# A change to a kernel

A Trainium2 kernel in raw Bass. Each change is traced through the code before it is run; then its result is given, and at the end why.

## The inputs

From the reference program:

~~~python
D_MODEL = 2048
BATCH = 1
SEQ = 256
DEPTH = 1
HEAD_DIM = 64
MIX_WIDTH = D_MODEL
SWA_WIDTH = 3 * MIX_WIDTH // 8
SWA_HEADS = SWA_WIDTH // HEAD_DIM
SWA_KV_HEADS = SWA_HEADS // 3
SWA_GROUP = SWA_HEADS // SWA_KV_HEADS
WINDOW = 128
SWA_BLOCK = 128
REL_BUCKETS = 32
REL_MAX_DIST = 128
GLA_WIDTH = 3 * MIX_WIDTH // 8
GLA_HEADS = 4
GLA_DV = GLA_WIDTH // GLA_HEADS
GLA_DK = GLA_DV // 2
GLA_LOWRANK = 16
GLA_CHUNK = 64
GATE_NORMALIZER = 16.0
GATE_LOG_MIN = -1.0
SB_WIDTH = MIX_WIDTH - SWA_WIDTH - GLA_WIDTH
SB_HEADS = SB_WIDTH // HEAD_DIM
SB_BLOCK = 128
D_FF = 4 * D_MODEL
RMS_EPS = 1e-6
NEG_INF = -1e30
PROJ_SIZES = (
    SWA_WIDTH, SWA_KV_HEADS * HEAD_DIM, SWA_KV_HEADS * HEAD_DIM,
    GLA_HEADS * GLA_DK, GLA_HEADS * GLA_DK, GLA_WIDTH, GLA_WIDTH, GLA_LOWRANK,
    SB_WIDTH, SB_WIDTH, SB_WIDTH,
)
PROJ_WIDTH = sum(PROJ_SIZES)
CTX_LEN = 256
GRID_W = 64
N_MIXERS = 3
MIXER_NA = 0
MIXER_GMLP = 1
MIXER_CONV = 2
NA_HEADS = 16
WIN_H = 8
WIN_W = 16
def setup_inputs(seed=0):
    out = dict(first_inputs(seed))
    for name, value in second_inputs(seed + 1).items():
        if name != "x":
            out[name + "_2"] = value
    return out
def setup_inputs(seed=0):
    import zlib
    import numpy as np
    out = dict(_drawn_inputs(seed))
    spreads = {}
    factors = {'swa_sinks': 4.052,
     'gla_gate_b': 4.154,
     'gla_norm': 3.685,
     'sb_out_norm': 2.789,
     'norm_mix_g_2': 8.0,
     'b_ada_2': 3.089,
     'na_q_g_2': 8.0,
     'na_k_g_2': 8.0,
     'na_rpb_2': 8.0,
     'ffn_conv_b_2': 27.274,
     'norm_ffn_g_2': 5.202}
    for name, (base, spread) in spreads.items():
        noise = np.random.default_rng([zlib.crc32(name.encode()), seed]).standard_normal(out[name].shape)
        drawn = base * np.exp(spread * noise) if base else spread * noise
        out[name] = __import__('jax').numpy.asarray(drawn.astype(out[name].dtype))
    for name, factor in factors.items():
        out[name] = (out[name] * factor).astype(out[name].dtype)
    return out
~~~

## The kernel

This version passes the check below. Parts that the changes do not touch are left out, as marked.

~~~python
import math
from contextlib import ExitStack, contextmanager
import numpy as np
import concourse.bass as bass
from concourse import mybir
F32 = mybir.dt.float32
F32R = mybir.dt.float32r
ACT = mybir.ActivationFunctionType
ALU = mybir.AluOpType
AXX = mybir.AxisListType.X
P = 128
S = 256
RT = S // P
D = 2048
# ... lines 15 to 17 left out
DK, DV, LR, CH = 96, 192, 16, 64
SB_W = 512
NH, NHD = 16, 128
GRID, WIN_W = 64, 16
# ... lines 22 to 26 left out
TAIL_W = 384
ADA_N = 8
# ... lines 29 to 41 stand in the diff
U_WO = U_NA + 12 * 8
U_FFN = U_WO + 8 * 4
# ... lines 44 to 65 left out
    first = np.clip(qc - WIN_W // 2, 0, GRID - WIN_W)
# ... lines 67 to 79 left out
NCOLS = C_CONV + 4 * 2 * FC
NROWS_DMA = 2 + 8 + 8
AHEAD = 2
NA_SCALE = float(NHD) ** -0.5
# ... lines 84 to 90 stand in the diff
    def mark(self, ins):
        ins.then_inc(self.sem, 1)
        self.n += 1
    def wait(self, back=0):
# ... lines 95 to 98 left out
    def done(self, ins):
        self.mark(ins)
        self.wait()
# ... lines 102 to 105 left out
        at = self.n
# ... lines 107 to 112 left out
def program(nc, t, out):
    ctx = ExitStack()
    with ctx:
# ... lines 116 to 123 left out
        ahi, alo = act2[:, 0], act2[:, 1]
        both = act2.rearrange("p h k t -> p h (k t)")
# ... lines 126 to 132 left out
        cols = sb("cols", [P, NCOLS])
        mods = sb("mods", [P, 96])
# ... lines 135 to 138 left out
        ps = ctx.enter_context(nc.psum_tensor("ps", [P, 8, 512], F32))
        G = [ps[:, 0:2, :], ps[:, 2:4, :]]
        Gf = [g.rearrange("p a b -> p (a b)") for g in G]
        X = [ps[:, 4 + b, :] for b in range(4)]
# ... lines 143 to 156 left out
        ident, ones = C("ident"), C("ones")
# ... lines 158 to 163 left out
        gq, gk = area(6144, 4, S), area(7168, 4, S)
# ... lines 165 to 168 left out
        g1, g2, g3 = (area(11520 + 1024 * i, 4, S) for i in range(3))
# ... lines 170 to 184 left out
        oT = area(0, NH, S)
# ... lines 186 to 193 left out
        ada2 = area(11520, 2, 4, TAIL_W)
        acc2 = area(14592, TAIL_W)
        gb = area(14976, D)
        gdiag = area(4096, D)
        gdiag2, gb2 = area(9472, D), area(11520, D)
# ... lines 199 to 209 left out
        acc3 = sb("acc3", [P, TAIL_W])
        tabp = acc3[:, 0:P]
        dec = sb("dec", [P, 16])
        nst = sb("nst", [P, 48])
# ... lines 214 to 220 stand in the diff
        unit_used = sem("unit_used")
        drained = [sem("drained0"), sem("drained1")]
# ... lines 223 to 229 left out
        ss_a, rstd_ok, turned, a_hi, a_lo = (sem(n) for n in ("ss_a", "rstd_ok", "turned", "a_hi", "a_lo"))
# ... lines 231 to 235 left out
        gla = {n: sem("gla_" + n) for n in ("gate", "l", "b", "eb", "ki", "d", "ke", "turn", "kend", "sc",
                                            "scm", "intra", "ic", "ds", "st", "inter", "add")}
        sbs = {n: sem("sb_" + n) for n in ("z", "l", "p", "c", "arg", "w", "o", "out")}
        mix_a, mix_v = sem("mix_a"), sem("mix_v")
# ... lines 240 to 246 left out
        ada_in = [sem(f"ada_in{i}") for i in range(4)]
        ada_done, ada_mm, ada_col = sem("ada_done"), sem("ada_mm"), sem("ada_col")
        tab_ok, tab_out, e_in, nf_in, ctx_in = (sem(n) for n in
            ("tab_ok", "tab_out", "e_in", "nf_in", "ctx_in"))
# ... lines 251 to 253 left out
        n_eh, n_s, n_t, n_nm, n_p, n_pn, n_tr, n_pt, n_o, n_oc = (sem("na_" + n) for n in
            ("bias", "scores", "logits", "max", "exp", "probs", "turned", "pt", "pv", "out"))
        n_sq, n_nsum, n_rs, n_norm = (sem("na_" + n) for n in ("sq", "nsum", "rs", "norm"))
        gb_mm, gb_ok, gb_rd = sem("gb_mm"), sem("gb_ok"), sem("gb_rd")
# ... lines 258 to 268 left out
        def plan(m, part, n):
            PLAN.setdefault(m, []).append((part, n))
# ... lines 271 to 273 left out
        for c in range(4):
            for i, part in ((0, "sb_a"), (2, "sb_b"), (3, "sb_c")):
                plan(51 + 3 * c + i, part, c)
        plan(52, "norm_a", 0)
# ... lines 278 to 288 stand in the diff
                if not (isinstance(u0, int) and u0 + j < RING):
                    sp.wait_ge(lo_done, u0 + (j - RING + 1))
                sp.dma_start(dst, src).then_inc(raw_full[j % RING], 16)
            def wide(u0, j, w, src, kk=2):
                dst = raw[:, j % RING, :].rearrange("p (k n) -> p k n", n=512)[:, 0:kk, 0:w]
# ... lines 294 to 299 left out
            for n, (name, c0, w) in enumerate(PANELS_IN):
                for j in range(8):
                    u = 8 * n + j
                    if name == "BV0":
# ... lines 304 to 306 left out
                        sp.dma_start(dst[:, :, 0:LR], w_in[:, 2 * j:2 * j + 2, 3584:3600]).then_inc(lr_ok[j % RING], 16)
# ... lines 308 to 311 left out
                    if u == 2:
# ... lines 313 to 324 stand in the diff
                cs = slice(512 * n, 512 * n + 512) if isinstance(n, int) else bass.ds(n * 512, 512)
                wide(n * 8 + U_OUT, j, 512, w_o[:, k:k + 2, cs])
# ... lines 327 to 381 left out
        def _(pool):
# ... lines 383 to 400 left out
            pool.dma_start(colrow[0:4, 2, 0:DK], t["gla_gate_b"][0].rearrange("(k n) -> k n", n=DK)).then_inc(rows_in, 16)
# ... lines 402 to 404 left out
                    .then_inc(rows_in, 16)
# ... lines 406 to 411 stand in the diff
            pool.dma_start(bias_dram, bass.AP(bias_row.tensor, 0, [[0, P], [1, 12 * S]])).then_inc(ft_out, 16)
# ... lines 413 to 417 left out
            own.done(pool.tensor_copy(bm[:, :, 0:P], bm[:, :, P:S]))
# ... lines 419 to 426 stand in the diff
                pool.dma_start(x[:, :, cs], t["x"].rearrange("b (r p) d -> p (b r) d", p=P)[:, :, cs]).then_inc(x_again, 16)
            wa = t["w_ada_2"][0].rearrange("(k p) n -> p k n", p=P)
            def ada_load(s, e, wait=True):
                if wait:
                    pool.wait_ge(ada_done, s * 8 + (e - 3))
# ... lines 432 to 442 left out
            def turn(e, off):
                n = (3, 4, 5).index(e)
                for at in range(8):
                    pool.wait_ge(a_hi, TURN_AT[e] + 2 * at + 2)
                    pool.wait_ge(a_f, KC * n + 2 * at + 2)
                    k = slice(2 * at, 2 * at + 2)
                    pool.tensor_tensor(alo[:, k, off:off + S], turned_f[:, at % 2],
                                       ahi[:, k, off:off + S].bitcast(F32), ALU.subtract).then_inc(a_lo, 2)
            def turn_lo(e, at):
# ... lines 452 to 458 left out
                else:
                    ks = slice(2 * at, 2 * at + 2)
                    pool.tensor_tensor(alo[:, ks, S:2 * S], turned_f[:, at % 2], ahi[:, ks, S:2 * S].bitcast(F32), ALU.subtract)\
                        .then_inc(a_lo, 2)
# ... lines 463 to 466 left out
# ... lines 467 to 491 stand in the diff
# ... lines 492 to 500 left out
            def split(u0, j, w=1024, extra=None):
                s = j % RING
                act.wait_ge(raw_full[s], u0 * 4 + 16 * (j // RING + 1))
                if extra:
                    act.wait_ge(*extra)
                if not (isinstance(u0, int) and u0 + j < RING):
                    act.wait_ge(unit_used, u0 + (j - RING + 1))
                a, b = (v[:, s, :] for v in (whi, raw))
                if w < 1024:
                    a, b = (v.rearrange("p (k n) -> p k n", n=512)[:, 0:2, 0:w] for v in (a, b))
                act.activation(a, b, ACT.Copy).then_inc(hi_done, 1)
            def turn(e, off, gain, shift=None, order=range(8), at_=range(8)):
                for at in at_:
                    act.wait_ge(turned, 8 * e + at + 1)
                    for c in range(2):
                        k = 2 * order[at] + c
                        z = X[at % 4][:, c * S:c * S + S]
                        b = shift(k) if shift else 0.0
                        act.activation(ahi[:, k, off:off + S], z, ACT.Identity, scale=gain(k), bias=b).then_inc(a_hi, 1)
# ... lines 520 to 528 left out
# ... lines 529 to 538 stand in the diff
# ... lines 539 to 626 left out
            def finish_a(part, n):
                if part == "norm_a":
                    a, b, w = ((0, 2, SWA_W), (10, 12, SB_W), (2, 10, DV))[n]
                    act.wait_ge(mix_v, n + 1)
                    own.done(act.activation(mrs[:, a:b], mss[:, a:b], ACT.Ln, scale=1.0 / w, bias=EPS))
                    act.activation(mrs[:, a:b], mrs[:, a:b], ACT.Exp, scale=-0.5).then_inc(mix_a, 1)
                if part == "gate":
                    v = sg[:, :, 384 * n:384 * n + 384]
                    if n == 0:
                        act.wait_ge(mix_v, 3)
                    act.wait_ge(drained[n], (D0_IN, D1_IN)[n])
                    own.done(act.activation(v, br[:, :, 384 * n:384 * n + 384], ACT.Abs))
                    own.done(act.activation(v, v, ACT.Exp, scale=-1.0))
                    act.activation(v, v, ACT.Ln, bias=1.0).then_inc(mix_a, 1)
# ... lines 641 to 652 stand in the diff
                else:
                    split(8 * n, j)
                if m % 8 == 0 and m:
                    evac_in(m // 8 - 1)
                for part, s in PLAN.get(m, []):
                    if part == "gla":
                        gla_a(s)
                    else:
                        {"swa": swa, "sb_": sb_a}.get(part[:3], finish_a)(part, s)
# ... lines 662 to 668 stand in the diff
                    own.done(act.activation(area(3072, 512), x[:, r, 512 * n:512 * n + 512], ACT.Square,
# ... lines 670 to 676 stand in the diff
                        panel_squares(n - 1)
            turn(2, 0, g_mlp, at_=range(6, 8))
# ... lines 679 to 764 left out
# ... lines 765 to 778 stand in the diff
                    act.activation(pT[:, T % 2, :], X[2], ACT.Copy).then_inc(n_pt, 1)
            def inv_rms(i, r):
                v = nrs[:, 512 * (r % 2):512 * (r % 2) + 512]
                act.wait_ge(n_nsum, i * 3 + (r + 1))
                act.wait_ge(n_norm, i * 3 + ((1 if r == 2 else 0) + AHEAD))
# ... lines 784 to 813 left out
            def heads_hi(chunks):
                for c in chunks:
# ... lines 816 to 828 stand in the diff
                split(U_WO, j)
# ... lines 830 to 847 left out
            g_ffn, b_ffn = (lambda k: coefs[:, 32 + k:33 + k]), (lambda k: mods[:, 48 + k:49 + k])
# ... lines 849 to 852 left out
            turn(5, 0, g_ffn, b_ffn, at_=(2,))
# ... lines 854 to 860 stand in the diff
                act.activation(zz[q][:, 0:S * nc_].rearrange("p (c t) -> p c t", t=S), Z[q][:, 0:nc_, S:2 * S], ACT.Copy)                    .then_inc(z_half, 1)
            def conv_a(pair, q, nc_, summed):
                act.wait_ge(drained[q], summed)
                dst = (held, cvt)[q]
                act.wait_ge(f_h, pair * 3 + AHEAD)
# ... lines 866 to 880 left out
            def conv_pair(pair, n_local, u0, nc_, before, down):
                for j in range(6, 22):
# ... lines 883 to 887 left out
# ... lines 888 to 895 stand in the diff
                with act.Fori(0, 4) as n:
# ... lines 897 to 904 left out
        def _(dve):
# ... lines 906 to 908 left out
            def f(ap):
                return ap.bitcast(F32)
            def split(u0, j, w=1024):
                s = j % RING
                dve.wait_ge(hi_done, u0 + (j + 1))
                a, b, c = wlo[:, s, :], raw[:, s, :], f(whi[:, s, :])
                if w < 1024:
                    a, b, c = (v.rearrange("p (k n) -> p k n", n=512)[:, 0:2, 0:w] for v in (a, b, c))
                dve.tensor_tensor(a, b, c, ALU.subtract).then_inc(lo_done, 1)
            def turn(e, off, gain, shift=None, order=range(8), at_=range(8)):
                for at in at_:
                    dve.wait_ge(a_hi, TURN_AT[e] + 2 * at + 2)
                    if shift and (at >= 2 or e == 4):
                        dve.wait_ge(a_lo, TURN_AT[e] + 2 * at - 2)
                    for c in range(2):
                        k = 2 * order[at] + c
                        z = X[at % 4][:, c * S:c * S + S]
                        hi = f(ahi[:, k, off:off + S])
                        if shift:
                            dve.tensor_scalar(turned_f[:, at % 2, c, :], z, gain(k), shift(k), ALU.mult, ALU.add)\
                                .then_inc(a_f, 1)
                        else:
                            dve.scalar_tensor_tensor(out=alo[:, k, off:off + S], in0=z, scalar=gain(k), in1=hi,
                                                     op0=ALU.mult, op1=ALU.subtract).then_inc(a_lo, 1)
# ... lines 933 to 942 left out
# ... lines 943 to 952 stand in the diff
                                     op0=ALU.min, op1=ALU.subtract).then_inc(cond_ok, 1)
# ... lines 954 to 998 left out
            def gla_v(n):
# ... lines 1000 to 1014 left out
                if n == 8:
# ... lines 1016 to 1027 stand in the diff
                        dve.wait_ge(gd["sc"], r + 1)
# ... lines 1029 to 1050 left out
                    dve.tensor_tensor(m, m, ps[p0:p0 + CH, 4:6, 0:384], ALU.add).then_inc(gd["add"], 1)
# ... lines 1052 to 1067 left out
            def finish_v(part, n):
# ... lines 1069 to 1094 left out
                if part == "gate":
# ... lines 1096 to 1107 left out
                    dve.wait_ge(mix_a, 5 + 2 * n)
# ... lines 1109 to 1115 stand in the diff
                if m == 5:
                    dve.wait_ge(colT, 2)
                    dve.tensor_copy(cols[:, 96:C_CONV], Gf[1][:, 96:C_CONV]).then_inc(cols_ok, 1)
# ... lines 1119 to 1124 stand in the diff
                for part, s in PLAN.get(m, []):
                    if part == "gla":
                        gla_v(s)
                    else:
# ... lines 1129 to 1142 stand in the diff
                    if j == (8 if n == 3 else 11):
                        dve.wait_ge(x_again, 64)
                        add_panel(n, n % 2, U_OUT + 8 * n + 8, drained[n % 2])
# ... lines 1146 to 1163 left out
            def ada_term(s, k, piece, acc, c, first):
                sc = cond[:, c + k:c + k + 1]
                if first:
                    return dve.tensor_scalar(acc, piece, sc, None, ALU.mult)
                return dve.scalar_tensor_tensor(out=acc, in0=piece, scalar=sc, in1=acc, op0=ALU.mult, op1=ALU.add)
# ... lines 1169 to 1294 left out
            def spread_early(m):
                if m == 1:
# ... lines 1297 to 1301 left out
                    dve.sem_inc(gb_ok, 1)
                if m == 5:
                    dve.wait_ge(gb_mm, 1)
                    dve.tensor_copy(gb[:, 0:1536].rearrange("p (a b) -> p a b", a=3), ps[:, 5:8, :]).then_inc(gb_rd, 1)
                if m == 8:
# ... lines 1307 to 1313 stand in the diff
                    if m == 0:
                        dve.wait_ge(eh_ok, i)
                    dve.wait_ge(n_s, a + 1)
                    dve.wait_ge(n_tr, a + (AHEAD - 1))
# ... lines 1318 to 1322 left out
                    dve.wait_ge(n_t, a + (1 + AHEAD))
                    own.done(dve.tensor_reduce(nst[:, m:m + 1], v, AXX, ALU.max))
                    dve.tensor_scalar(nst[:, 4 + m:5 + m], nst[:, m:m + 1], -1.0, None, ALU.mult).then_inc(n_nm, 1)
# ... lines 1326 to 1334 stand in the diff
                if r < 2:
# ... lines 1336 to 1338 left out
                else:
# ... lines 1340 to 1361 stand in the diff
                    if m == 0 and not first:
                        ada_out(i - 1, 1)
                    if not (first and m == 0):
                        split(u0, m + 3)
                    if first:
# ... lines 1367 to 1374 stand in the diff
                    if m in (6, 7):
# ... lines 1376 to 1413 stand in the diff
                v = x[:, :, bass.ds(n * 512, 512)]
# ... lines 1415 to 1446 left out
            turn(5, 0, g_ffn, b_ffn, at_=(2,))
# ... lines 1448 to 1454 stand in the diff
                dve.tensor_tensor(z, z, Z[q][:, 0:nc_, 0:S], ALU.add).then_inc(drained[q], 1)
            def conv_v(pair, q, nc_, summed):
                dst = (held, cvt)[q]
# ... lines 1458 to 1479 left out
            def conv_pair(pair, n_local, u0, nc_, before):
                for j in range(6, 22):
# ... lines 1482 to 1486 left out
# ... lines 1487 to 1494 stand in the diff
                with own.loop(0, 2, 2) as n:
# ... lines 1496 to 1513 left out
        def _(pe):
# ... lines 1515 to 1560 left out
            def turn_rows(e, src, ready, order=range(8), at_=range(8)):
                for w in ready:
                    pe.wait_ge(*w)
                for at in at_:
                    if at >= 4 or e == 4:
                        pe.wait_ge(a_lo, TURN_AT[e] + 2 * (at - 4) + 2)
                    for c in range(2):
                        for r in range(RT):
                            k = 2 * order[at] + c
                            o = X[at % 4][:, c * S + P * r:c * S + P * r + P]
                            ins = pe.transpose(o, src[:, r, P * k:P * k + P], ident)
                    ins.then_inc(turned, 1)
# ... lines 1573 to 1576 left out
            def first_steps(steps):
                for at in steps:
                    turn_rows(0, xs, [(xr_a, at // 2 + 1), (xr_v, at // 2 + 1)], at_=(at,))
# ... lines 1580 to 1680 left out
            def sb_p(part, c):
# ... lines 1682 to 1701 left out
                else:
# ... lines 1703 to 1710 left out
# ... lines 1711 to 1718 stand in the diff
# ... lines 1719 to 1721 left out
                if j == 0:
                    if n >= 2:
# ... lines 1724 to 1731 stand in the diff
# ... lines 1732 to 1764 left out
            for n in range(4):
                q = n % 2
# ... lines 1767 to 1773 stand in the diff
                    if n and j == 5:
                        turn_rows(2, x, [(drained[1 - q], (D0_IN, D1_IN)[1 - q] + (n - 1) // 2 + 1)],
                                  at_=range(2 * n - 2, 2 * n))
            def ada_sums(lat, o, ready, n=3, cx=None):
                pe.wait_ge(*ready)
                for c in range(n):
                    ins = pe.matmul(o[:, c:c + 1], lat[:, P * c:P * c + P], ones[:, 0:1], start=True, stop=True)
                if cx is not None:
                    for c in range(n):
                        ins = pe.matmul(o[:, 8 + c:9 + c], cx[:, P * c:P * c + P], ones[:, 0:1], start=True, stop=True)
                ins.then_inc(ada_mm, 1)
# ... lines 1785 to 1853 left out
            def first_keys():
# ... lines 1855 to 1862 left out
                for m in range(4):
                    pe.wait_ge(a_lo, TURN_AT[4] + 4 * m + 4)
# ... lines 1865 to 1871 stand in the diff
                    if m == 0:
# ... lines 1873 to 1892 stand in the diff
                    if T == 0:
                        pe.wait_ge(drained[1], i + D_MLP[1])
                    if qb == 0:
                        pe.wait_ge(n_oc, i * 2 + (hh - 2 + AHEAD))
# ... lines 1897 to 1905 left out
            def na_turn(i, first):
# ... lines 1907 to 1909 left out
                for m in range(4 if first else 0, 12):
# ... lines 1911 to 1951 left out
                    if first and m == 4:
                        pe.wait_ge(gb_ok, 1)
                        pe.wait_ge(a_lo, OT_AT)
# ... lines 1955 to 1979 stand in the diff
                for j in range(8):
# ... lines 1981 to 1993 stand in the diff
                    turn_rows(5, xs, [(xs_a, 4 + at // 2 + 1), (xs_v, 4 + at // 2 + 1)], at_=(at,))
# ... lines 1995 to 2046 left out
~~~

## The check

Each version is built for the chip and then run in the instruction-level simulator with its race detector on. The run must end, and the outputs must be finite and agree with the reference within bounds. A version can fail by a data race, a semaphore race, a deadlock, NaN or inf, wrong values, a read of memory that it has not written, or a refusal by the build. The simulator fills memory that was never written with NaN and refuses most reads of bytes that still belong to an earlier tile.

## Change 1, to the kernel above

~~~diff
--- before.py
+++ after.py
@@ -29,13 +29,13 @@
 CTX_G = 3
 PANELS_IN = [
     ("Q0", 0, 384), ("Q1", 384, 384), ("KV", 768, 512), ("CQ", 3600, 512), ("CK", 4112, 512), ("CV", 4624, 512),
-    ("GQ", 1280, 384), ("GK", 1664, 384), ("BV0", 2048, 400), ("BV1", 2432, 384), ("BR0", 2816, 384),
+    ("GQ", 1280, 384), ("BV0", 2048, 400), ("GK", 1664, 384), ("BV1", 2432, 384), ("BR0", 2816, 384),
     ("BR1", 3200, 384),
 ]
 ORDER_OUT, EARLY = [0, 1, 2, 6, 7, 3, 4, 5], 6
 RING = 4
 U_IN = 0
-BIAS_U = 44
+BIAS_U = 24
 U_OUT = U_IN + 8 * len(PANELS_IN)
 U_MLP = U_OUT + 8 * 4
 U_NA = U_MLP + 8 * 32
@@ -84,7 +84,7 @@
 NA_OWN = 36
 TURN_AT = [0, KC, 2 * KC, 3 * KC, 4 * KC, 6 * KC]
 OT_AT = 5 * KC
-FIRST_TAIL = {5: (0,), 6: (1,), 7: (2,), 8: (3, 4, 5), 9: (6, 7, 8), 10: (9, 10), 11: (11,)}
+FIRST_TERMS = {7: range(16, 19), 8: range(19, 23), 9: range(23, 27), 10: range(27, 30), 11: range(30, 32)}
 class Steps:
     def __init__(self, eng, sem):
         self.eng, self.sem, self.n, self.turns = eng, sem, 0, []
@@ -214,7 +214,7 @@
         coefs = sb("coefs", [P, 48])
         bias_row = nc.dram_tensor("swa_bias_row", [12, S], F32, kind="Internal").ap()
         bias_dram = nc.dram_tensor("swa_bias_scratch", [P, 12 * S], F32, kind="Internal").ap()
-        tab_dram = nc.dram_tensor("na_table_scratch", [112, GRID, P], F32, kind="Internal").ap()
+        tab_dram = nc.dram_tensor("na_table_scratch", [112, P], F32, kind="Internal").ap()
         eb_dram = nc.dram_tensor("na_bias_scratch", [P, 16 * 384], F32, kind="Internal").ap()
         raw_full = [sem(f"raw_full{i}") for i in range(RING)]
         hi_done, lo_done = sem("hi_done"), sem("lo_done")
@@ -278,11 +278,12 @@
         plan(55, "norm_b", 0)
         plan(64, "norm_a", 1)
         plan(66, "norm_b", 1)
-        for n, m in ((0, 73), (8, 75), (1, 78), (2, 81), (3, 82), (4, 83), (5, 84), (6, 85), (7, 86)):
+        for n, m in ((0, 65), (8, 68), (9, 73), (1, 76), (2, 81), (3, 82), (4, 83), (5, 84), (6, 85), (7, 86)):
             plan(m, "gla", n)
-        plan(88, "norm_a", 2)
-        plan(91, "gate", 0)
+        plan(87, "norm_a", 2)
+        plan(89, "gate", 0)
         plan(92, "turn", 0)
+        plan(93, "turn", 1)
         @block.sync
         def _(sp):
             def load(u0, j, dst, src):
@@ -313,12 +314,13 @@
                         sp.dma_start(cst[:, P:], t["consts"][:, P:]).then_inc(cst_in, 16)
                     if u == BIAS_U:
                         sp.wait_ge(tab_out, 16)
-                    if BIAS_U <= u < BIAS_U + NH * 2:
-                        h, half = divmod(u - BIAS_U, 2)
-                        src = bass.AP(tab_dram.tensor, (7 * h + 1 - half) * GRID * P + GRID - 1,
-                                      [[P - 1, GRID], [GRID * P, 6], [1, GRID]])
-                        dst = eb_dram[GRID * half:GRID * half + GRID, 384 * h:384 * h + 384].rearrange("p (a b) -> p a b", b=GRID)
-                        sp.dma_start(dst, src).then_inc(e_in, 16)
+                    if BIAS_U <= u < BIAS_U + GRID:
+                        g = u - BIAS_U
+                        for half in range(2):
+                            src = bass.AP(tab_dram.tensor, (1 - half) * P + GRID - 1 - g, [[7 * P, NH], [P, 6], [1, GRID]])
+                            at = GRID * half + g
+                            sp.dma_start(eb_dram[at:at + 1, :].rearrange("p (h a b) -> (p h) a b", h=NH, a=6), src)\
+                                .then_inc(e_in, 16)
             w_o = t["w_out"][0].rearrange("(k p) n -> p k n", p=P)
             def out_unit(n, j):
                 k = 2 * ORDER_OUT[j]
@@ -406,6 +408,8 @@
             own.done(pool.memset(tabp[0:112, :], 0.0))
             for h in range(NH):
                 pool.dma_start(tabp[7 * h:7 * h + 7, 48:79], t["na_rpb_2"][0, h, 4:11, :]).then_inc(tab_ok, 16)
+            pool.wait_ge(tab_ok, 16 * NH)
+            pool.dma_start(tab_dram, tabp[0:112, :]).then_inc(tab_out, 16)
             pool.wait_ge(ft_ok, 1)
             pool.dma_start(bias_row, fT[0:12, :]).then_inc(ft_row, 16)
             pool.wait_ge(ft_row, 16)
@@ -419,8 +423,6 @@
             m = C("swamask").unsqueeze(1).to_broadcast([P, 12, S])
             pool.wait_ge(cst_in, 16)
             pool.tensor_tensor(bm[:, :, :], bm[:, :, :], m, ALU.add).then_inc(bm_ok, 1)
-            pool.wait_ge(tab_ok, 16 * NH)
-            pool.dma_start(tab_dram, tabp[0:112, :].unsqueeze(1).to_broadcast([112, GRID, P])).then_inc(tab_out, 16)
             for n in (0, 3, 1, 2):
                 pool.wait_ge(turned, 8 + (EARLY if n in (0, 3) else 8))
                 cs = slice(512 * n, 512 * n + 512)
@@ -467,25 +469,32 @@
             for at in range(8):
                 turn_lo(4, at)
             pool.wait_ge(x2_ok, 1)
-            def attention_loads(i):
-                for q in range(8):
+            def attention_loads(i, blocks=range(8)):
+                for q in blocks:
                     s, c = q // 4, q % 4
-                    pool.wait_ge(ada_done, i * 8 + (64 + q - 1))
+                    pool.wait_ge(ada_done, i * 8 + (64 + q - 5))
                     pool.dma_start(ada2[:, q % 2, :, :],
-                                   wa[:, 4 * c:4 * c + 4, bass.ds(i * 768 + (6144 + s * TAIL_W), TAIL_W)])\
+                                   wa[:, 4 * c:4 * c + 4, bass.ds(i * 768 + (6144 + (s - 1) * TAIL_W), TAIL_W)])\
                         .then_inc(ada_in[q % 2], 16)
                     if q == 7:
                         pool.wait_ge(n_eh, i * 16 + 16)
                         rows_ = eh.rearrange("p h (a b) -> p (h a) b", b=GRID)
                         pool.tensor_tensor(rows_, rows_, C("namask").unsqueeze(1).to_broadcast([P, 12, GRID]), ALU.add)\
                             .then_inc(eh_ok, 1)
-                    if q == 3:
+                    if q == max(3, blocks[0]) and len(blocks) + blocks[0] == 8:
                         pool.wait_ge(n_t, i * 4 + AHEAD)
                         pool.dma_start(eh, eb_dram.rearrange("p (h c) -> p h c", c=384)[:, bass.ds(i * 2, 2), :])\
                             .then_inc(n_eh, 16)
-            pool.wait_ge(e_in, 32 * NH)
-            with pool.Fori(0, 8) as i:
+            pool.wait_ge(e_in, 32 * GRID)
+            attention_loads(0, range(4, 8))
+            with pool.Fori(1, 8) as i:
                 attention_loads(i)
+            attention_loads(8, range(2))
+            for c in range(16):
+                pool.wait_ge(a_hi, OT_AT + c + 1)
+                pool.tensor_tensor(alo[:, c, S:2 * S], oT[:, c, :], ahi[:, c, S:2 * S].bitcast(F32), ALU.subtract)\
+                    .then_inc(a_lo, 1)
+            attention_loads(8, range(2, 4))
             turn(5, 0)
         @block.scalar
         def _(act):
@@ -529,10 +538,11 @@
             for c in range(4):
                 act.activation(xs[:, 0, pieces[c]], x[:, 0, pieces[c]], ACT.Copy, scale=rstd[:, 0:1]).then_inc(xr_a, 1)
             act.wait_ge(cols_ok, 1)
-            for m in range(3):
-                turn(0, 0, lambda k: cols[:, k:k + 1], at_=(2 * m, 2 * m + 1))
-                split(0, m, 384)
-            turn(0, 0, lambda k: cols[:, k:k + 1], at_=(6, 7))
+            split(0, 0, 384)
+            for at in range(8):
+                turn(0, 0, lambda k: cols[:, k:k + 1], at_=(at,))
+                if 1 <= at < 7:
+                    split(0, at, 384)
             cc = cols[:, 64:96]
             own.done(act.activation(cond[:, :], cc, ACT.Abs))
             own.done(act.activation(cond[:, :], cond[:, :], ACT.Exp, scale=-1.0))
@@ -641,12 +651,14 @@
                     act.wait_ge(mix_v, 4 + 2 * n)
                     act.activation(v, v, ACT.Exp).then_inc(mix_a, 1)
                 if part == "turn":
-                    at_ = (range(EARLY), range(EARLY, 8))[n]
+                    at_ = (range(4), range(4, EARLY), range(EARLY, 8))[n]
                     turn(1, S, lambda k: cols[:, R_MIXG + k:R_MIXG + k + 1], order=ORDER_OUT, at_=at_)
             for m in range(8 * len(PANELS_IN)):
                 n, j = divmod(m + 3, 8)
                 if m == 24:
                     act.wait_ge(cols_ok, 3)
+                if m < 4:
+                    continue
                 if n < len(PANELS_IN):
                     name, _, w = PANELS_IN[n]
                     split(8 * n, j, w, (lr_ok[j % RING], 16 * (j // RING + 1)) if name == "BV0" else None)
@@ -662,7 +674,9 @@
             split(U_OUT, 3)
             evac_in(len(PANELS_IN) - 1)
             finish_a("gate", 1)
-            finish_a("turn", 1)
+            for j in range(4, 7):
+                split(U_OUT, j)
+            finish_a("turn", 2)
             def panel_squares(n):
                 act.wait_ge(drained[n % 2], (D0_IN, D1_IN)[n % 2] + n // 2 + 1)
                 for r in range(RT):
@@ -670,7 +684,7 @@
                                             accum_out=psq[:, r, n:n + 1]))
             g_mlp = lambda k: cols[:, 16 + k:17 + k]
             for n in range(4):
-                for j in range(4, 12):
+                for j in range(4 if n else 7, 12):
                     split(U_OUT, 8 * n + j)
                     if n and j == 9:
                         turn(2, 0, g_mlp, at_=range(2 * n - 2, 2 * n))
@@ -765,14 +779,14 @@
             act.activation(frms[:, 2, :], frms[:, 2, :], ACT.Exp, scale=-0.5).then_inc(r1_ok, 1)
             for at in range(3, 8):
                 turn_step(4, at)
-            def attend_a(i, m):
+            def attend_a(i, m, lag=0):
                 if m < 4:
                     a = i * 4 + (m - 4)
                     act.wait_ge(n_nm, a + 1)
                     act.activation(pr[:, m % 2, :], pr[:, m % 2, :], ACT.Exp, bias=nst[:, 4 + m:5 + m],
                                    accum_out=nst[:, 8 + m:9 + m]).then_inc(n_p, 1)
-                if 1 <= m <= 4:
-                    T = m - 1
+                if 1 <= m - lag <= 4:
+                    T = m - 1 - lag
                     a = i * 4 + (T - 4)
                     act.wait_ge(n_tr, a + (1 + AHEAD))
                     act.wait_ge(n_o, a + (AHEAD - 1))
@@ -816,13 +830,15 @@
                     act.wait_ge(n_oc, AHEAD + (NH - 2 if c < NH - 2 else NH))
                     act.activation(ahi[:, c, S:2 * S], oT[:, c, :], ACT.Copy).then_inc(a_hi, 1)
             act.wait_ge(unit_used, U_WO)
-            heads_hi((0, 1))
+            heads_hi(range(4))
             act.activation(vv, Gf[1].rearrange("p (c t) -> p c t", t=S), ACT.Copy).then_inc(drained[1], 1)
             split(U_WO, 3)
-            for m in range(6):
-                attend_a(8, m)
-                heads_hi((2 * m + 2, 2 * m + 3))
-                split(U_WO, 4 + m)
+            for m in range(7):
+                attend_a(8, m, 1)
+                if m < 6:
+                    split(U_WO, 4 + m)
+                if m < 5:
+                    heads_hi((2 * m + 4, 2 * m + 5))
             heads_hi((14, 15))
             junk_w = area(7424, 512)
             for j in range(10, 35):
@@ -854,7 +870,10 @@
             scale_piece(3, xs, x, frms[:, 1, 0:1])
             turn(5, 0, g_ffn, b_ffn, at_=(3,))
             split(U_FFN, 3)
-            turn(5, 0, g_ffn, b_ffn, at_=(4, 5, 6, 7))
+            for j in (4, 5):
+                turn(5, 0, g_ffn, b_ffn, at_=(j,))
+                split(U_FFN, j)
+            turn(5, 0, g_ffn, b_ffn, at_=(6, 7))
             act.preload_act_table_set("silu_and_others")
             def conv_copy(pair, q, nc_, used):
                 act.wait_ge(unit_used, used)
@@ -888,8 +907,6 @@
                     if j == 13:
                         conv_silu(pair, nc_)
                 hidden_hi(pair, n_local, nc_, down)
-            for j in range(4, 6):
-                split(U_FFN, j)
             with act.Fori(0, 2) as g:
                 with act.Fori(0, 4) as n:
                     conv_pair(g * 4 + n, n, g * 96 + n * 16 + U_FFN, 4, [g * 6 + n + D_WO[q] for q in range(2)], g * 96 + U_FFN)
@@ -943,10 +960,11 @@
             dve.wait_ge(colT, 1)
             dve.tensor_copy(cols[:, 0:96], Gf[1][:, 0:96]).then_inc(cols_ok, 1)
             dve.wait_ge(cols_ok, 1)
-            for m in range(3):
-                turn(0, 0, lambda k: cols[:, k:k + 1], at_=(2 * m, 2 * m + 1))
-                split(0, m, 384)
-            turn(0, 0, lambda k: cols[:, k:k + 1], at_=(6, 7))
+            split(0, 0, 384)
+            for at in range(8):
+                turn(0, 0, lambda k: cols[:, k:k + 1], at_=(at,))
+                if 1 <= at < 7:
+                    split(0, at, 384)
             cc = cols[:, 64:96]
             dve.wait_ge(cond_ok, 1)
             dve.scalar_tensor_tensor(out=cond[:, :], in0=cc, scalar=0.0, in1=cond[:, :],
@@ -1016,12 +1034,14 @@
                     dve.wait_ge(gd["eb"], 3)
                     own.done(dve.scalar_tensor_tensor(out=gq[0:DK], in0=gq[0:DK], scalar=float(DK) ** -0.5,
                                                       in1=g2[0:DK], op0=ALU.mult, op1=ALU.mult))
-                    own.done(dve.tensor_tensor(g3[0:DK], g3[0:DK], gk[0:DK], ALU.mult))
                     b4 = g1[0:DK].rearrange("p h (c t) -> p (h c) t", t=CH)
                     o4 = g2[0:DK].rearrange("p h (c t) -> p (h c) t", t=CH)
                     last = b4[:, :, CH - 1:CH].to_broadcast([DK, 16, CH])
                     dve.tensor_tensor(o4, last, b4, ALU.subtract).then_inc(gd["d"], 1)
+                if n == 9:
+                    dve.wait_ge(drained[0], 9)
                     dve.wait_ge(gd["ke"], 1)
+                    own.done(dve.tensor_tensor(g3[0:DK], g3[0:DK], gk[0:DK], ALU.mult))
                     dve.tensor_tensor(g2[0:DK], g2[0:DK], gk[0:DK], ALU.mult).then_inc(gd["ki"], 1)
                 if n == 1:
                     for r in range(RT):
@@ -1109,7 +1129,7 @@
                     y = x[:, :, 768 + 384 * n:768 + 384 * n + 384]
                     dve.tensor_tensor(y, y, v, ALU.mult).then_inc(mix_v, 1)
                 if part == "turn":
-                    at_ = (range(EARLY), range(EARLY, 8))[n]
+                    at_ = (range(4), range(4, EARLY), range(EARLY, 8))[n]
                     turn(1, S, lambda k: cols[:, R_MIXG + k:R_MIXG + k + 1], order=ORDER_OUT, at_=at_)
             for m in range(8 * len(PANELS_IN)):
                 n, j = divmod(m + 3, 8)
@@ -1119,6 +1139,8 @@
                     dve.tensor_copy(fT[0:12, :], Gf[1][0:12, S:2 * S]).then_inc(ft_ok, 1)
                     dve.tensor_copy(cols[:, C_CONV:NCOLS], Gf[1][:, 512:512 + NCOLS - C_CONV]).then_inc(cols_ok, 1)
                     dve.wait_ge(cols_ok, 3)
+                if m < 4:
+                    continue
                 split(8 * n, j, PANELS_IN[n][2] if n < len(PANELS_IN) else 1024)
                 if m % 8 == 0 and m:
                     evac_in(m // 8 - 1)
@@ -1129,14 +1151,16 @@
                         {"swa": swa, "sb_": sb_v}.get(part[:3], finish_v)(part, s)
             split(U_OUT, 3)
             finish_v("gate", 1)
-            finish_v("turn", 1)
+            for j in range(4, 7):
+                split(U_OUT, j)
+            finish_v("turn", 2)
             def add_panel(n, q, used, done):
                 dve.wait_ge(unit_used, used)
                 v = x[:, :, 512 * n:512 * n + 512] if isinstance(n, int) else x[:, :, bass.ds(n * 512, 512)]
                 dve.tensor_tensor(v, v, G[q], ALU.add).then_inc(done, 1)
             g_mlp = lambda k: cols[:, 16 + k:17 + k]
             for n in range(4):
-                for j in range(4, 12):
+                for j in range(4 if n else 7, 12):
                     split(U_OUT, 8 * n + j)
                     if n and j == 9 - n // 3:
                         turn(2, 0, g_mlp, at_=range(2 * n - 2, 2 * n))
@@ -1307,7 +1331,7 @@
                     dve.wait_ge(gb_mm, 2)
                     dve.tensor_copy(gb[:, 1536:D], X[1]).then_inc(gb_rd, 1)
             KG, QG = cols[:, R_KG:R_KG + 1], cols[:, R_QG:R_QG + 1]
-            def attend_v(i, m):
+            def attend_v(i, m, lag=0):
                 if m < 4:
                     a = i * 4 + (m - 4)
                     hh, qb = m // 2, m % 2
@@ -1326,9 +1350,9 @@
                     dve.wait_ge(n_p, a + 1)
                     own.done(dve.reciprocal(nst[:, 12 + m:13 + m], nst[:, 8 + m:9 + m]))
                     dve.tensor_scalar(v, v, nst[:, 12 + m:13 + m], None, ALU.mult).then_inc(n_pn, 1)
-                if m in (3, 5):
-                    hh = (m - 3) // 2
-                    dve.wait_ge(n_o, i * 4 + (m - 5 + AHEAD))
+                if m - lag in (3, 5):
+                    hh = (m - lag - 3) // 2
+                    dve.wait_ge(n_o, i * 4 + (m - lag - 5 + AHEAD))
                     dve.tensor_copy(oT[:, bass.ds(i * 2 + (hh - 2), 1), :], X[3][:, 0:S].unsqueeze(1)).then_inc(n_oc, 1)
             def norm(i, r):
                 dve.wait_ge(n_rs, i * 6 + (2 * r + 2 + AHEAD))
@@ -1340,22 +1364,23 @@
                     dve.scalar_tensor_tensor(out=qT.rearrange("p a b -> p (a b)"), in0=X[0], scalar=QG,
                                              in1=nrs[:, 0:512], op0=ALU.mult, op1=ALU.mult).then_inc(n_norm, 1)
             def ada_tail(i, slot):
-                ks = ([3 * slot + c for c in range(3)] if slot < 4 else [8 + slot] if slot < 8 else
-                      [16 + 4 * (slot - 8) + c for c in range(4)])
+                ada_terms(i, [3 * slot + c for c in range(3)] if slot < 4 else [8 + slot] if slot < 8 else
+                          [16 + 4 * (slot - 8) + c for c in range(4)])
+            def ada_terms(i, ks):
                 for kk in ks:
                     s, k = divmod(kk, 16)
                     q = kk // 4
                     if k % 4 == 0:
-                        dve.wait_ge(ada_in[q % 2], i * 64 + (16 * 16 + 16 * (q // 2) + 16))
-                    ins = ada_term(s, k, ada2[:, q % 2, k % 4, :], (acc2, acc3[:, :])[s], 0, k == 0)
+                        dve.wait_ge(ada_in[q % 2], i * 64 + (16 * 16 + 16 * (q // 2) - 16))
+                    ins = ada_term(s, k, ada2[:, q % 2, k % 4, :], (acc3[:, :], acc2)[s], 0, k == 0)
                     if k % 4 == 3:
                         ins.then_inc(ada_done, 1)
-                        dve.wait_ge(ada_done, i * 8 + (64 + q + 1))
+                        dve.wait_ge(ada_done, i * 8 + (64 + q - 3))
                     else:
                         own.done(ins)
             def ada_out(i, s):
-                dve.wait_ge(ada_mm, i * 2 + (ADA_N + s + 1))
-                dve.tensor_copy(mods[:, bass.ds(i * 6 + (48 + 3 * s), 3)], X[1][:, 4 * s:4 * s + 3]).then_inc(ada_col, 1)
+                dve.wait_ge(ada_mm, i * 2 + (ADA_N + s))
+                dve.tensor_copy(mods[:, bass.ds(i * 6 + (45 + 3 * s), 3)], X[1][:, 4 * s:4 * s + 3]).then_inc(ada_col, 1)
             def na_turn(i, first):
                 u0 = i * 12 + U_NA
                 for m in range(12):
@@ -1367,8 +1392,7 @@
                         if m == 0:
                             residual_rows()
                         spread_early(m)
-                        for slot in FIRST_TAIL.get(m, ()):
-                            ada_tail(i, slot)
+                        ada_terms(i, FIRST_TERMS.get(m, ()))
                     else:
                         attend_v(i, m)
                         ada_tail(i, m)
@@ -1376,38 +1400,36 @@
                         norm(i, m - 6)
                     if m == 10:
                         norm(i, 2)
-                        ada_out(i, 0)
+                        if not first:
+                            ada_out(i, 0)
             na_turn(0, True)
             with own.loop(1, 8, NA_OWN) as i:
                 na_turn(i, False)
-            def heads_lo(chunks):
-                for c in chunks:
-                    dve.wait_ge(a_hi, OT_AT + c + 1)
-                    dve.tensor_tensor(alo[:, c, S:2 * S], oT[:, c, :], f(ahi[:, c, S:2 * S]), ALU.subtract).then_inc(a_lo, 1)
             ada_out(7, 1)
-            heads_lo((0, 1))
             split(U_WO, 3)
-            for m in range(6):
-                attend_v(8, m)
-                heads_lo((2 * m + 2, 2 * m + 3))
-                split(U_WO, 4 + m)
-            heads_lo((14, 15))
+            for m in range(7):
+                attend_v(8, m, 1)
+                if m < 6:
+                    split(U_WO, 4 + m)
             def ffn_gate(j):
-                if j == 11:
+                if 11 <= j < 19:
+                    ada_terms(8, range(2 * j - 22, 2 * j - 20))
+                if j == 21:
+                    ada_out(8, 0)
                     dve.wait_ge(ada_col, ADA_N + 16)
                     own.done(dve.tensor_tensor(mods[:, 48:96], mods[:, 48:96], cols[:, C_ADAB + 48:C_ADAB + 96], ALU.add))
                     dve.scalar_tensor_tensor(out=coefs[:, 32:48], in0=mods[:, 64:80], scalar=1.0, in1=cols[:, 48:64],
                                              op0=ALU.add, op1=ALU.mult).then_inc(coef_ok, 1)
-                if 11 <= j < 15:
-                    b = j - 11
+                if 22 <= j < 26:
+                    b = j - 22
                     for c in range(4 * b, 4 * b + 4):
                         own.mark(dve.tensor_scalar(gdiag2[:, P * c:P * c + P], ident, mods[:, 80 + c:81 + c], None, ALU.mult))
                     own.wait()
                     dve.sem_inc(gb_ok, 1)
-                if j in (15, 17, 19, 21):
-                    b = (j - 15) // 2
+                if 30 <= j < 34:
+                    b = j - 30
                     dve.wait_ge(gb_mm, b + 3)
-                    dve.tensor_copy(gb2[:, 512 * b:512 * b + 512], X[0]).then_inc(gb_rd, 1)
+                    dve.tensor_copy(gb2[:, 512 * b:512 * b + 512], X[b]).then_inc(gb_rd, 1)
             def add_gated(n, q, used, done, count, gate, acc=G):
                 dve.wait_ge(unit_used, used)
                 gg = gate[:, bass.ds(n * 512, 512)].unsqueeze(1).to_broadcast([P, RT, 512])
@@ -1448,7 +1470,10 @@
             scale_piece(3, xs, x, frms[:, 1, 1:2])
             turn(5, 0, g_ffn, b_ffn, at_=(3,))
             split(U_FFN, 3)
-            turn(5, 0, g_ffn, b_ffn, at_=(4, 5, 6, 7))
+            for j in (4, 5):
+                turn(5, 0, g_ffn, b_ffn, at_=(j,))
+                split(U_FFN, j)
+            turn(5, 0, g_ffn, b_ffn, at_=(6, 7))
             def conv_sum(pair, q, nc_):
                 dve.wait_ge(z_half, pair * 2 + (q + 1))
                 z = zz[q][:, 0:S * nc_].rearrange("p (c t) -> p c t", t=S)
@@ -1487,8 +1512,6 @@
                     if j == 20:
                         hidden(pair, nc_)
                 hidden_lo(pair, n_local, nc_)
-            for j in range(4, 6):
-                split(U_FFN, j)
             with own.loop(0, 2, 12) as g:
                 with own.loop(0, 4, 2) as n:
                     conv_pair(g * 4 + n, n, g * 96 + n * 16 + U_FFN, 4, [g * 6 + n + D_WO[q] for q in range(2)])
@@ -1711,8 +1734,8 @@
                     ins.then_inc(sbs["o"], 1)
             def finish_p(part, n):
                 if part == "turn":
-                    at_ = (range(EARLY), range(EARLY, 8))[n]
-                    turn_rows(1, x, [(mix_v, (5, 7)[n]), (gla["add"], 3)], order=ORDER_OUT, at_=at_)
+                    at_ = (range(4), range(4, EARLY), range(EARLY, 8))[n]
+                    turn_rows(1, x, [(mix_v, (5, 5, 7)[n]), (gla["add"], 3)], order=ORDER_OUT, at_=at_)
             before = {0: 0, 1: 0}
             for m in range(8 * len(PANELS_IN)):
                 n, j = divmod(m, 8)
@@ -1724,8 +1747,8 @@
                         pe.wait_ge(drained[q], before[q])
                     before[q] += 5 if name == "KV" else 1
                 if n == 0:
-                    if j < 4:
-                        first_steps(((0, 1, 2, 3), (4,), (5,), (6, 7))[j])
+                    if j < 5:
+                        first_steps(((0, 1, 2, 3), (4,), (5,), (6,), (7,))[j])
                     pe.wait_ge(a_lo, 2 * j + 2)
                     if j == 5:
                         other_columns()
@@ -1767,7 +1790,7 @@
                 pe.wait_ge(drained[q], (D0_IN, D1_IN)[q] + n // 2)
                 for j in range(8):
                     if n == 0 and j == RING:
-                        finish_p("turn", 1)
+                        finish_p("turn", 2)
                     if n == 0:
                         pe.wait_ge(a_lo, TURN_AT[1] + 2 * j + 2)
                     unit_rows(U_OUT, 8 * n + j, q, 2 * ORDER_OUT[j], S, final=2 * ORDER_OUT[-1] + 1)
@@ -1865,7 +1888,7 @@
                     half_keys(m, *w(m), own_rows, 0, False).then_inc(unit_used, 1)
                     if m == 0:
                         own_steps(range(6, 8))
-            def attend_p(i, m):
+            def attend_p(i, m, lag=0):
                 if m < 4:
                     a = i * 4 + (m - 4)
                     hh, qb = m // 2, m % 2
@@ -1873,20 +1896,20 @@
                         pe.wait_ge(n_norm, i * 3 + AHEAD)
                     pe.wait_ge(n_t, a + AHEAD)
                     if m == 0:
-                        pe.wait_ge(ada_col, i * 2 + ADA_N)
+                        pe.wait_ge(ada_col, i * 2 + (ADA_N - 1))
                     pe.matmul(X[1], qT[:, hh, P * qb:P * qb + P], kT[:, hh, :], start=True, stop=True).then_inc(n_s, 1)
-                if 1 <= m <= 4:
-                    T = m - 1
+                if 1 <= m - lag <= 4:
+                    T = m - 1 - lag
                     a = i * 4 + (T - 4)
                     pe.wait_ge(n_pn, a + 1)
                     pe.wait_ge(n_pt, a + AHEAD)
-                    if m == 1:
+                    if T == 0:
                         pe.wait_ge(n_rs, i * 6 + AHEAD)
                     for k in range(4):
                         ins = pe.transpose(X[2][:, P * k:P * k + P], pr[:, T % 2, P * k:P * k + P], ident)
                     ins.then_inc(n_tr, 1)
-                if 2 <= m <= 5:
-                    T = m - 2
+                if 2 <= m - lag <= 5:
+                    T = m - 2 - lag
                     hh, qb = T // 2, T % 2
                     a = i * 4 + (T - 4)
                     pe.wait_ge(n_pt, a + (1 + AHEAD))
@@ -1955,25 +1978,25 @@
                         for b in range(3):
                             ins = pe.matmul(X[1 + b], ones, gdiag[:, 512 * b:512 * b + 512], start=True, stop=True)
                         ins.then_inc(gb_mm, 1)
-                    if first and m == 6:
+                    if first and m == 7:
                         pe.wait_ge(gb_rd, 1)
                         pe.matmul(X[1], ones, gdiag[:, 1536:D], start=True, stop=True).then_inc(gb_mm, 1)
                     if not first:
                         attend_p(i, m)
                     if m in (6, 7):
                         norm_sums(i, m - 6)
-                    if m == 9:
-                        if first:
-                            pe.wait_ge(gb_rd, 2)
-                        ada_sums(acc2, X[1], (ada_done, i * 8 + (64 + 4)))
+                    if m == 9 and not first:
+                        ada_sums(acc3, X[1], (ada_done, i * 8 + 64))
                     if m == 10:
                         norm_sums(i, 2)
                     if m == 11:
-                        ada_sums(acc3, X[1][:, 4:8], (ada_done, i * 8 + (64 + 8)))
+                        if first:
+                            pe.wait_ge(gb_rd, 2)
+                        ada_sums(acc2, X[1][:, 4:8], (ada_done, i * 8 + (64 + 4)))
             na_turn(0, True)
             with pe.Fori(1, 8) as i:
                 na_turn(i, False)
-            attend_p(8, 0)
+            attend_p(8, 0, 1)
             for n in range(4):
                 q = n % 2
                 pe.wait_ge(drained[q], n // 2 + D_NA[q])
@@ -1981,13 +2004,15 @@
                     if n == 0:
                         pe.wait_ge(a_lo, OT_AT + 2 * j + 2)
                     unit_rows(U_WO, 8 * n + j, q, 2 * j, S)
-                    if n == 0 and j < 5:
-                        attend_p(8, j + 1)
-                    if 8 * n + j in (11, 13, 15, 17):
-                        b = (8 * n + j - 11) // 2
-                        pe.wait_ge(gb_ok, b + 2)
-                        pe.wait_ge(gb_rd, b + 2)
-                        pe.matmul(X[0], ones, gdiag2[:, 512 * b:512 * b + 512], start=True, stop=True).then_inc(gb_mm, 1)
+                    if n == 0 and j < 6:
+                        attend_p(8, j + 1, 1)
+                    if 8 * n + j == 17:
+                        ada_sums(acc3, X[1], (ada_done, 128))
+                    if 8 * n + j == 26:
+                        pe.wait_ge(gb_rd, 2)
+                        for b in range(4):
+                            pe.wait_ge(gb_ok, b + 2)
+                            pe.matmul(X[b], ones, gdiag2[:, 512 * b:512 * b + 512], start=True, stop=True).then_inc(gb_mm, 1)
             pe.wait_ge(gb_rd, 6)
             def ffn_steps(steps):
                 for at in steps:
~~~

### Trace

1. The diff, in order.
 - `PANELS_IN` swaps GK and BV0: BV0 becomes panel 7 (G[1]), GK panel 8 (G[0]). `BIAS_U` 24.
 - `FIRST_TERMS` replaces `FIRST_TAIL`. `tab_dram` shrinks to [112, P].
 - `PLAN`: gla 0, 8, 9, 1; norm_a 2; gate 0; turn split in three.
 - SP: 128 bias DMAs on `e_in`. Pool: `tab_out` earlier; `attention_loads` shifted by half a step; Pool takes the `oT` low halves.
 - ACT/DVE: splits 3 to 6 interleaved with turn 0; gk products moved to n == 9; out splits 4 to 6 moved; ffn splits 4, 5 moved.
 - Attention tail gains `lag`. ADA counts shift. `ffn_gate` is rescheduled; PE gb sums go to X[0..3] at unit 26.

2. Bias table. The old source element was row 7h+1-half+a, copy p, column 63-p+b. The new offset `(1 - half) * P + GRID - 1 - g` plus 7P·h + P·a + b gives the same row and column with g = p. The largest row is 105+1+5 = 111, and columns span 0 to 126, so the read stays in bounds. The destination row of 6144 = 16·6·64, and p of size 1 merges contiguously with h. Units 24..87 lie below 96, giving 128 DMAs and 2048 on `e_in`; Pool waits `32 * GRID` = 2048. SP waits `tab_out` 16 first, and Pool issues that after `tab_ok` 256. Closed.

3. Is `acc3` (aliased by `tabp`) overwritten while its DMA reads? DVE first writes it in turn 1, after `ada_in`; Pool issued that load after `e_in`, whose DMAs followed `tab_out`. Ordered by completion semaphores, as the Trainium skill on DMA requires.

4. First panel. ACT: split 0, turn 0, turn 1, split 1, ..., turn 6, split 6, turn 7. PE: steps 0-3, unit 0; step 4, unit 1; step 5, unit 2; step 6, unit 3; step 7, unit 4. Split 4 waits `unit_used` 1, and unit 0 needs only turn 0 and split 0. Split 5 waits 2, and unit 1 has split 1. Split 6 waits 3, and unit 2 has split 2. Turn 7 needs unit 3, which has split 3. The `m < 4` skips remove exactly units 3..6. No cycle.

5. GK. `drained[0]` counts Q0 1, KV 5, CK 1, GQ 1, GK 1 = 9, and DVE waits 9. Evacuation of panel 8 stands at m = 72 and gla 9 at 73. GQ is out at 56, BV0 at 64, before gla 0 at 65. `ki` still follows both gk products. The PE and ACT bodies of gla, including where PE waits `ki` and what n = 9 does there, are left out; no printed line contradicts the move.

6. Output turn. Steps 0-3 at 92, 4-5 at 93, 6-7 at out unit 4. PE wants `mix_v` 5, 5, 7; gate 0 at 89 follows evacuation 10 at 88, and gate 1 precedes splits 4..6 on DVE. ACT split 6 waits units 0..2, which need steps 0..2 and splits 0..2. Turn 2 needs PE past unit 3, which has split 3. Unit 7 is then first in `range(4 if n else 7, 12)`. No unit is split twice.

7. ADA counts. The first new block is i=0, q=4: Pool waits 64+4-5 = 63; DVE waits `ada_in[0]` 256+32-16 = 272, the first new increment; done becomes 65 = 64+4-3. i=1, q=0: 304 after 288, done 69. i=8, q=3: done 128, as PE waits. Columns: i=0 s=1 starts at 6144; i=8 s=0 at 11904, ending at 12288. `ada_mm`: i=0 s=1 gives 9, i=1 s=0 gives 10, i=8 s=0 gives 24; `ada_out` waits the same. `mods` goes 48..50 first and 93..95 last. `attend_p` waits `ada_col` 2i+7: 9 at i=1, 23 at i=8, met by `ada_out(7, 1)`.

8. Accumulator reuse. acc3 is complete at slot 7, summed at m = 9, read back by `ada_out(i, 0)` at 10, rewritten at the next slot 0. acc2 starts at slot 8; `ada_out(i-1, 1)` at m = 0 precedes it. In the first turn terms 16..31 use acc2 only. X[1] there: PE m = 7 waits `gb_rd` 1, DVE copies at m = 8, and PE m = 11 waits `gb_rd` 2. The per-loop count of own steps stays, because 32 terms remain.

9. `eh`. `blocks=range(4, 8)` fires at q = 4; `range(8)` at 3; `range(2)` and `range(2, 4)` sum to 2 and 4, so no load. Nine mask steps do not arise: q = 7 runs for i = 0..7, matching `n_eh` 16..128 and `eh_ok` waits 1..8.

10. Lagged tail. At step m DVE overwrites `pr[:, m % 2]`, the slot T = m-2 uses. Is that a race? `dve.wait_ge(n_tr, a + (AHEAD - 1))` asks for T = m-2, because completion of T gives its a + 3. Is it a cycle? PE step m makes scores m, then transposes m-2 after ACT's copy of m-3, which stands in ACT step m-1 ahead of `split(U_WO, 4 + m)`. ACT split 3+m waits unit m-1, which PE issues before its step m. Unit m-1 needs heads to 2m-1; ACT gave 0..3 at first and 2m'+5 after step m', so step m-3 suffices. The last step, 6, does PV T = 3 on PE and the head 15 copy on DVE; `heads_hi((14, 15))` follows, before unit 7. Closed.

11. Pool's low halves. `alo` is written after `a_hi`, and ACT's `act.wait_ge(unit_used, U_WO)` precedes those, covering old PE reads. `oT` is covered by ACT's `n_oc` wait. `a_lo` is raised 16 times by Pool, then by Pool's turn 5 in program order, so `OT_AT + 2 * j + 2` keeps its meaning. Blocks 2, 3 of i=8 wait 125, 126; DVE reaches these at j = 12, 14 and needs block 2 at j = 15.

12. PE at unit 17 waits `ada_done` 128, from DVE j = 18. ACT split 18 needs 15 units used, so no cycle. DVE j = 21 waits `ada_mm` 24. At unit 26 PE waits `gb_ok` 5, from DVE j = 25, whose split needs unit 21. X[1] was read before `gb_ok`; X[3] likewise by DVE; X[2] is covered by `n_pt`. `gb_mm` 3..6 meet DVE j = 30..33, and PE waits `gb_rd` 6 before turn 5 uses X. DVE's call range for `ffn_gate` is left out; ACT's companion loop is `range(10, 35)`.

13. Overlaps: `gb2` at 11520..13568 lies on `ada2` 11520..14592. The last ada2 read is j = 18 on DVE and the first gb2 write j = 30, after `own` and `ada_done` waits. `gdiag2` 9472..11520 misses ada2.

14. FFN splits 4 and 5 wait for units 0 and 1. PE steps up to 7 need `a_lo` only for at ≤ 3, turned before split 4. Even if PE does all steps before unit 0, no cycle appears; the exact PE order is left out.

15. No fault is found. The riskiest new access is the lagged write of `pr[:, m % 2]`, closed by `dve.wait_ge(n_tr, a + (AHEAD - 1))`; next is gk, closed by `dve.wait_ge(drained[0], 9)`. What remains is the unprinted gla code on PE and ACT, where a wait on `ki` or a fixed `drained` count would hang. The forecast is a pass.

Verdict before the run: it passes the check (chance of passing: 76 in 100).

### Result

The version failed with a data race.

~~~text
PsumBankConflict: PSUM bank conflict (core 0): PE WRITE(ps) and the earlier DVE READ(ps) both use PSUM bank 6, partitions 0-31, and nothing orders them: the earlier instruction is DVE instruction #1039 and engine PE is only synchronized with DVE instructions through #1036.
Prior Instruction I-6149 : DVE TensorCopy wait:S[gb_mm]>=1 out=[dt.float32@arena_set+14976:[[17152, 128], [1, 1536]]] in=[dt.float32@ps_set+2560:[[4096, 128], [1, 1536]]]  update:S[gb_rd]++1
Current Instruction I-13948 :  PE Matmult wait:S[na_rs]>=2 out=[dt.float32@ps_set+3072:[[4096, 128], [1, 512]]] in=[dt.float32@arena_set+9472:[[17152, 128], [1, 512]], dt.float32@cst_set+128:[[1600, 128], [1, 128]]] start_tensor_calc=True stop_tensor_calc=True tile_size=(128, 128) tile_position=(0, 0)  update:S[na_nsum]++1
~~~

## Trying a fix

The earlier instruction is DVE's copy of `ps[:, 5:8, :]` into `gb` at step 5: 1536 columns from column 2560, banks 5 to 7. The current one is PE's `na_nsum` matmul, 512 columns from 3072, bank 6, which is `X[2]`. It belongs to `norm_sums(i, m - 6)` at step 6 of the first turn, and the one wait that the message shows on it is for `na_rs`. Before the change, PE waited for `gb_rd` 1 at step 6, ahead of that call, so one wait guarded both the last `gdiag` matmul and the norm sums. The line `if first and m == 7:` moved the wait past the first sums. Trace step 8 looked only at `X[1]`. A repair must order the copy before step 6's sums. Keeping the wait at 6 does so, while the matmul stays at 7; step 7's sums are covered too.

~~~diff
--- before.py
+++ after.py
@@ -1979,6 +1979,7 @@
                             ins = pe.matmul(X[1 + b], ones, gdiag[:, 512 * b:512 * b + 512], start=True, stop=True)
                         ins.then_inc(gb_mm, 1)
+                    if first and m == 6:
+                        pe.wait_ge(gb_rd, 1)
                     if first and m == 7:
-                        pe.wait_ge(gb_rd, 1)
                         pe.matmul(X[1], ones, gdiag[:, 1536:D], start=True, stop=True).then_inc(gb_mm, 1)
                     if not first:
~~~

PE now passes `gb_rd` 1 before any norm sums, so the copy of banks 5 to 7 has finished. The wait stands where the passing version had it, and DVE's step 5 needs only `gb_mm` 1 from PE step 4, so no cycle appears. No count changes. The remaining risk is a second fault behind this one: the later matmul's `gdiag` bytes, the lagged tail or the `gb2` schedule, parts of which rest on left-out lines. Chance of passing: 70 in 100.

The patched version passed the check.

The pass confirms that `gb_rd` 1 before step 6's sums orders PE's write after DVE's copy. It cures the fault: the matmul stays at 7, and only the later wait is given up. It was not run on a chip. The forecast's "needs only `gb_mm` 1" is false: DVE's `split(u0, m + 3)` also waits for `hi_done`. The claim of no cycle rested partly on left-out lines; the pass bears it out. The body of `norm_sums` is left out too: that the matmul belongs to it, at step 6, is read from `na_nsum` and the wait for `na_rs` in the message.

## Why change 1 failed

The Trainium skill on PSUM decides the case: accesses by two engines to one bank and quadrant must be ordered, whichever columns they touch. A chip is exposed too: the skill says an overlap raises `PSUM_COLLISION` and colliding reads mostly return wrong data. An early write could also replace values meant for `gb` before they are copied.

The trace in hindsight. Step 8 looked too narrowly. It wrote "X[1] there: PE m = 7 waits `gb_rd` 1, DVE copies at m = 8" and followed only the bank that the moved matmul writes. Step 1 did not list the move at all, so no step asked which PE instructions now run before the wait.

The printed code gave the warning: `if m in (6, 7):` with `norm_sums(i, m - 6)` stands just below the moved block. The body of `norm_sums` is left out, but X has only four banks and DVE's copy reads three of them, which was ground enough for suspicion.

Step 15 is false where it says what remains: it placed the remaining risk in the gla code and in a hang, and named `pr` as the riskiest access. The patched version passes with both unchanged. Step 10's count for `pr` holds on a recount: with T = m-2 both sides give 4i+m-3.

To carry over. When a change moves a wait later in an engine's program, list every access of that engine between the old and the new place. Compare each with the accesses that the wait had put before it, in PSUM by bank and quadrant. Where two conflict, something else must order them, such as another wait.
